# A change to a kernel

A Trainium2 kernel in Tile. Each change is traced through the code before it is run; then its result is given, and at the end why.

## The inputs

From the reference program:

~~~python
D_MODEL = 1024
BATCH = 1
SEQ = 512
DEPTH = 2
N_MIXERS = 4
RMS_EPS = 1e-6
LN_EPS = 1e-5
NEG_INF = -1e30
BIG = 1e9
D_FF = -(-8 * D_MODEL // (3 * 256)) * 256
CONV_WIDTH = 31
NSA_HEAD_DIM = 64
NSA_HEADS = D_MODEL // NSA_HEAD_DIM
NSA_KV_GROUPS = 4
NSA_CMP_BLOCK = 32
NSA_CMP_STRIDE = 16
NSA_SLC_BLOCK = 64
NSA_TOP_N = 16
NSA_LOCAL_BLOCKS = 2
NSA_WINDOW = 512
NSA_Q_CHUNK = 32
NSA_PROJ = NSA_HEADS * NSA_HEAD_DIM + 6 * NSA_KV_GROUPS * NSA_HEAD_DIM + 3 * NSA_HEADS
ROPE_THETA = 500000.0
ROPE_DIMS = NSA_HEAD_DIM // 4
S5_GROUP = 16
S5_STATE = 64
S5_N_GROUPS = D_MODEL // S5_GROUP
POOL_WINDOWS = (2, 4, 8, 16)
POOL_GROUP = D_MODEL // len(POOL_WINDOWS)
kernel_name = 'hybrid_conv_nsa_s5_pool_trunk'
~~~

The reference program's inputs, by name, type and shape:

~~~text
x: float32 [1, 512, 1024]
positions: int32 [512]
norm_mix: float32 [2, 1024]
norm_ffn: float32 [2, 1024]
ffn_w_in: float32 [2, 1024, 5632]
ffn_w_out: float32 [2, 2816, 1024]
conv_w_in: float32 [1, 1024, 2048]
conv_b_in: float32 [1, 2048]
conv_w_dw: float32 [1, 31, 1024]
conv_b_dw: float32 [1, 1024]
conv_ln_g: float32 [1, 1024]
conv_ln_b: float32 [1, 1024]
conv_w_out: float32 [1, 1024, 1024]
nsa_w_in: float32 [1, 1024, 2608]
nsa_q_gain: float32 [1, 64]
nsa_k_gain: float32 [1, 3, 64]
nsa_cmp_pos: float32 [1, 2, 32, 64]
nsa_cmp_w1: float32 [1, 2, 2048, 64]
nsa_cmp_b1: float32 [1, 2, 64]
nsa_cmp_w2: float32 [1, 2, 64, 64]
nsa_w_out: float32 [1, 1024, 1024]
s5_lam_re: float32 [0, 64, 64]
s5_lam_im: float32 [0, 64, 64]
s5_log_step: float32 [0, 64]
s5_b_re: float32 [0, 64, 64, 16]
s5_b_im: float32 [0, 64, 64, 16]
s5_c_re: float32 [0, 64, 16, 64]
s5_c_im: float32 [0, 64, 16, 64]
s5_d: float32 [0, 1024]
s5_w_glu: float32 [0, 1024, 2048]
s5_b_glu: float32 [0, 2048]
pool_w: float32 [0, 4, 256, 256]
pool_scale: float32 [0, 1024]
~~~

## The kernel

This version passes the check below. Parts that the changes do not touch are left out, as marked.

~~~python
import math
from contextlib import ExitStack
import numpy as np
import concourse.bass as bass
import concourse.tile as tile
from concourse import mybir
from concourse._compat import with_exitstack
F32 = mybir.dt.float32
F32R = mybir.dt.float32r
BF16 = mybir.dt.bfloat16
I32 = mybir.dt.int32
AF = mybir.ActivationFunctionType
ALU = mybir.AluOpType
AX = mybir.AxisListType
PSUM = bass.MemoryType.PSUM
P = 128
T = 512
D = 1024
NK = 8
# ... lines 20 to 22 left out
TAPS = 31
# ... lines 24 to 29 left out
V_BA, V_BG, V_BDW, V_LNG, V_LNB = 32, 40, 48, 56, 64
# ... lines 31 to 34 left out
C_CADD = 128
C_CMUL = C_CADD + 256
NCST = C_CMUL + 128
N_MASK = 0
N_VM = 128
N_SEL = N_VM + 256
N_ST = N_SEL + 64
N_E = N_ST + 12
NNSA = N_E + 768
DVE_CONV = (0, 2, 3)
POOL_CONV = (1,)
# ... lines 46 to 58 stand in the diff
WARM0 = 10
WARMS = {"t": 2, "r": 5}
ROOT_AT = (8, 21)
LOW_LAG = 3
QV_ORDER = (0, 1, 2, 3, 4, 5, 6, 7, 8, 9)
VW = (304, 256)
NSA_HOOKS = ("", "", "a", "b", "", "", "", "lc")
Q_MID = {0: ("oa", "kz"), 1: ("ob",), 2: ("k0", "k1", "cm", "kr"), 4: ("s2", "qz", "m", "v3"), 5: ("qr",),
         6: ("s3", "v4"), 7: ("s4", "v5")}
Q_END = {0: ("ka",), 1: ("kc",), 2: ("k2", "k3", "v2"), 3: ("k4", "k5"), 4: ("qa",), 5: ("o",),
         7: ("p", "p0")}
VHOOKS = (((("s5", "p1"), "z1", (), ("zr", "z2")), (("p4", "p5", "p6"), (), (), ()),
           ((), (), (), ("p2", "p3", "p7"))),
          (((), (), "S0", "S1"), ("S2", "S3", ("S4", "p8"), "S5"), ((), "S6", "S7", ())))
EVAC_V = ((1, 3), (1, 3))
ATT = {
    "PE": "S03 f2:2 f11:2 f10:2 a S00 S02 S13 C:2 b S01 c S10 f01:1 f00:1 O2:2 O1:2 O3:2 O0:2 d S12 S11",
    "DVE": "a b R12:1 R11:1 R03 Ef11:2 R00 r12:1 R02 Ef10:2 c r10:1 R01 R13 r02 R10 L:3 d r00",
    "ACT": "X13:1 Ef2:2 X12:1 a b X10:1 c H:3 X11:1 X03 X00 X02 X01 d Ef01:1 Ef00:1",
# ... lines 78 to 82 left out
FFN_H = ((1, 1), (2, 2))
NREG = 4
NST = NF - NREG
# ... lines 86 to 98 left out
OUT_SUMS = ((2, 3, (2,)), (3, 3, (2, 0)), (5, 3, (2, 0, 1)), (6, 0, (2,)))
# ... lines 100 to 105 left out
def _two_pi_pieces():
    rest, out = 2.0 * math.pi, []
    for _ in range(4):
# ... lines 109 to 116 left out
def trunk(ctx: ExitStack, tc: tile.TileContext, A, out):
    nc = tc.nc
    cst = ctx.enter_context(tc.tile_pool(name="cst", bufs=1))
    xp = ctx.enter_context(tc.tile_pool(name="xp", bufs=1))
    wp = ctx.enter_context(tc.tile_pool(name="wp", bufs=3))
    tp = ctx.enter_context(tc.tile_pool(name="tp", bufs=2))
    hx = [ExitStack()]
    hps = [hx[0].enter_context(tc.tile_pool(name="hp", bufs=1, reuse_waits="tile"))]
    cnt = [0]
    def nm(s):
        cnt[0] += 1
        return f"{s}_{cnt[0]}"
# ... lines 129 to 171 left out
    raws, raw_dma, split, los = {}, {}, {}, set()
    pin = {}
    def after(a, b):
        if b is not None:
            tc.add_manual_dep(a.ins, b.ins.name, mybir.DependencyInfo(
                mybir.DependencyClass.NoSync, mybir.DependencyReason.DATA), reason="order")
        return a
    state = {"next": 0, "end": 18}
    hold = [False]
# ... lines 181 to 184 left out
    def w_dma(i, eng=None):
        if i in raws or i >= len(units):
            return
        ap, cols = units[i]
        t = wp.tile([P, 1024], F32, tag="wr", name=f"wr{i}")
        raw_dma[i] = parted(after((eng or nc.sync).dma_start(t[:, :cols], ap), state.get("behind")))
        raws[i] = t
    def w_hi(i):
        if i in split or i >= len(units):
            return
        w_dma(i)
        cols = units[i][1]
        hi = wp.tile([P, 1024], F32R, tag="wh", name=f"wh{i}", bufs=2)
        lo = wp.tile([P, 1024], F32R, tag="wl", name=f"wl{i}", bufs=2)
        state["wh"] = parted(after(nc.scalar.activation(hi[:, :cols], raws[i][:, :cols], AF.Copy), pin.get(AF)))
        split[i] = (hi, lo)
    def w_lo(i=None):
        i = state["next"] if i is None else i
        if i in los or i not in split:
            return
        cols = units[i][1]
        hi, lo = split[i]
        parted(after(nc.vector.tensor_tensor(lo[:, :cols], raws[i][:, :cols], hi[:, :cols], ALU.subtract), pin.get(ALU)))
        los.add(i)
# ... lines 209 to 231 left out
    cb = cx0.enter_context(tc.tile_pool(name="cb", bufs=1, side="right"))
    ph = cb.tile([P, NPH], F32, name="ph")
# ... lines 234 to 239 left out
    def v(col, n=1):
        return vec[:, col:col + n]
    ones1 = cst.tile([P, 1], F32, name="ones1")
    nc.gpsimd.memset(ones1, 1.0 / D)
    onesb = cst.tile([P, P], F32, name="onesb")
# ... lines 245 to 248 left out
        held(nc.tensor.matmul(ps, wh, xh, start=first, stop=False))
        held(nc.tensor.matmul(ps, wh, xl, start=False, stop=False))
        held(nc.tensor.matmul(ps, wl, xh, start=False, stop=last))
# ... lines 252 to 256 left out
        for _ in range(3):
# ... lines 258 to 267 left out
    def warm(ps, n, behind=None):
        for _ in range(n):
            after(nc.tensor.matmul(ps.rearrange("p (a b) -> p a b", a=4), zb,
                                   zb[:, None, :].to_broadcast([P, 4, P]), start=True, stop=True), behind)
    hh, hl = [None] * NK, [None] * NK
    def split_hi(m, gcol):
        hh[m] = hps[0].tile([P, T], F32R, tag=f"hh{m}", name=nm(f"hh{m}"))
        parted(nc.scalar.activation(hh[m], x[m], AF.Copy, scale=v(gcol + m)))
    def split_lo(m, gcol):
        hl[m] = hps[0].tile([P, T], F32R, tag=f"hl{m}", name=nm(f"hl{m}"))
# ... lines 278 to 292 left out
        ps = pool.tile([P, T], F32, tag=tag, name=nm("ssq"))
# ... lines 294 to 300 left out
    def norm_b(r, pool, tag):
        ps2 = pool.tile([P, T], F32, tag=tag, name=nm("rbc"))
        for t in range(4):
            held(nc.tensor.matmul(ps2[:, t * P:(t + 1) * P], r[:, t:t + 1].to_broadcast([P, P]), ident,
                                  start=True, stop=True))
        R = tp.tile([P, T], F32, tag="Rb", name=nm("Rb"), bufs=1)
        nc.scalar.activation(R, ps2, AF.Copy)
        return R
    def proj_start(pool, tag, xh, xl, hooks=None, pre=None, low_last=False):
        hooks = hooks or {}
        pss = [pool.tile([P, T], F32, tag=tag, name=nm("pp")) for _ in range(4)]
        if pre:
            pre(0)
        for i in range(4):
            wh, wl = next_w()
            for k2 in range(2):
                k = 2 * i + k2
                if pre and k + 1 < NK:
                    pre(k + 1)
                for m in range(4):
                    c = slice(k2 * T + m * P, k2 * T + (m + 1) * P)
                    if low_last:
                        first, last = k == 0, k == NK - 1
                        kept = tc.keep_in_program_order
                        kept(nc.tensor.matmul(pss[m], wh[:, c], xh[k], start=first, stop=False))
                        kept(nc.tensor.matmul(pss[m], wl[:, c], xh[k], start=False, stop=False))
                        if m < 3:
                            continue
                        for n in range(4):
                            c = slice(k2 * T + n * P, k2 * T + (n + 1) * P)
                            kept(nc.tensor.matmul(pss[n], wh[:, c], xl[k], start=False, stop=last))
                        continue
                    mm3(pss[m], wh[:, c], wl[:, c], xh[k], xl[k], k == 0, k == NK - 1)
                    if (k, m) in hooks:
                        hooks[k, m]()
                if k2 == 0:
                    w_lo()
# ... lines 338 to 362 stand in the diff
                kept = tc.keep_in_program_order
                kept(nc.tensor.matmul(ps, wh[:, c], xh[k], start=k == 0, stop=False))
                kept(nc.tensor.matmul(ps, wh[:, c], xl[k], start=False, stop=False))
                kept(nc.tensor.matmul(ps, wl[:, c], xh[k], start=False, stop=k == NK - 1))
            else:
                mm3(ps, wh[:, c], wl[:, c], xh[k], xl[k], k == 0, k == NK - 1)
            if k == 3:
                w_lo()
                if mid:
                    mid()
        return ps
    angles = [tc.dram_tile([P, T], F32, name=nm("angle")) for _ in range(2)]
    def rope_tables(new, follow):
        pos = new(I32)
        pf, n, sinT, cosT = (new(F32) for _ in range(4))
# ... lines 378 to 381 left out
        yield lambda: follow(nc.gpsimd.dma_start(pos, A["positions"].partition_broadcast(P)))
        yield g("tensor_copy", pf, pos)
        yield g("tensor_scalar", pf, pf, v(V_INVF), None, ALU.mult)
        yield g("tensor_scalar", n, pf, 1.0 / (2.0 * math.pi), big, ALU.mult, ALU.add)
        yield g("tensor_scalar", n, n, -big, None, ALU.add)
        for c in _two_pi_pieces():
            yield g("scalar_tensor_tensor", pf, n, -c, pf, ALU.mult, ALU.add)
        yield g("tensor_scalar", pf, pf, lim, -lim, ALU.min, ALU.max)
        yield lambda: (follow(nc.scalar.activation(sinT, pf, AF.Sin)), follow(nc.scalar.activation(n, pf, AF.Abs)),
                       follow(nc.scalar.activation(cosT, n, AF.Sin, bias=halfpi, scale=-1.0)))
        yield g("tensor_scalar", sinT, sinT, v(V_SGN), None, ALU.mult)
        yield lambda: (nc.gpsimd.dma_start(angles[0], cosT), nc.gpsimd.dma_start(angles[1], sinT))
    def conv_module():
        with ExitStack() as cx:
            cp = cx.enter_context(tc.tile_pool(name="cp", bufs=1, side="right"))
            ct = cx.enter_context(tc.tile_pool(name="ct", bufs=2, side="right"))
            pa = cx.enter_context(tc.tile_pool(name="pa", bufs=1, space=PSUM))
            px = ExitStack()
            pm = px.enter_context(tc.tile_pool(name="pm", bufs=4, space=PSUM))
            pc = px.enter_context(tc.tile_pool(name="pc", bufs=2, space=PSUM))
            warm(pc.tile([P, T], F32, tag="pc", name="warm"), WARM0)
            u = [cp.tile([P, 32 + T], F32, tag=f"u{i}", name=f"u{i}") for i in range(NK)]
            for i in range(NK):
                nc.gpsimd.memset(u[i][:, :32], 0.0)
            vch = [t[:, 32:] for t in u]
            vt = [None] * NK
            band = {}
            def load_band(j):
                t = cp.tile([P, 320, 16], F32, tag="bd", bufs=BAND_BUFS, name=f"bd{j}")
                for h in range(2):
                    tc.keep_in_program_order(nc.gpsimd.dma_start(t[:, 160 * h:160 * h + 160], A["bands"][j, :, 160 * h:160 * h + 160]))
                band[j] = t
            pend = [pm.tile([P, T], F32, tag="pm", name=nm("pp")) for _ in range(2)]
            pe = tc.keep_in_program_order
            hold[0] = True
            def square(k):
                pe(nc.scalar.activation(vch[k], x[k], AF.Square))
            def gather(a, b):
                pe(nc.vector.tensor_tensor(vch[a], vch[a], vch[b], ALU.add))
            for i in range(NK // 2):
                a, b = 2 * i, 2 * i + 1
                split_hi(a, V_NM0)
                if i == 3:
                    split_hi(b, V_NM0)
                    w_hi(i)
                else:
                    w_hi(i)
                    split_hi(b, V_NM0)
                split_lo(a, V_NM0)
                if i == 3:
                    split_lo(b, V_NM0)
                    w_lo(i)
                else:
                    w_lo(i)
                    split_lo(b, V_NM0)
                state["next"] += 1
                for k in range(i, i + 4):
                    w_dma(k)
                if i == 2:
                    load_tables()
                wh, wl = split[i]
                for w, z, k in (((wh, hh, a), (wh, hl, a), (wl, hh, a), (wh, hh, b), (wl, hh, b), (wh, hl, b)) if i < 3
                                else ((wh, hh, a), (wh, hh, b), (wh, hl, a), (wh, hl, b), (wl, hh, a), (wl, hh, b))):
                    for m in range(2):
                        c = slice(k % 2 * 256 + m * P, k % 2 * 256 + (m + 1) * P)
                        pe(nc.tensor.matmul(pend[m], w[:, c], z[k], start=k == 0 and w is wh and z is hh,
                                            stop=k == NK - 1 and z is (hh if w is wl else None) and i == 3))
            for k in range(6):
                square(k)
            w_hi(4)
            square(6)
            square(7)
            w_hi(5)
# ... lines 455 to 458 left out
            gather(0, 4)
            w_lo(4)
            gather(0, 6)
            gather(0, 7)
            w_lo(5)
            hold[0] = False
            acc = vch[0]
            held = ct.tile([P, 1], F32, name="held", bufs=1)
            tc.keep_in_program_order(nc.gpsimd.tensor_copy(held, hl[NK - 1][:, :1]))
            for n in range(BAND_BUFS):
                load_band(n)
# ... lines 470 to 535 stand in the diff
                        taps.pop(0)()
            def views():
                z = tc.dram_tile([8, P, 64], F32, name=nm("swap"))
                return z.rearrange("r p t -> p r t"), z.rearrange("r (c g) t -> (r c) g t", g=8)
            def conv_pe_load(i):
# ... lines 541 to 585 stand in the diff
            def ln_shift(i):
# ... lines 587 to 615 stand in the diff
                ce, q, n = sh["g", PE_CONV[j]]
                for g0 in range(0, 8, n):
# ... lines 618 to 626 stand in the diff
                ps = pm.tile([P, 4, 2, 2, 32], F32, tag="pm", name="lnrt")
                for b in range(4):
                    w = nc.tensor.transpose(ps[:, b].rearrange("p a b c -> p (a b c)"),
                                            rows[:, 2 * b:2 * b + 2].rearrange("p a t -> p (a t)"), ident)
                last["pe"] = w
                st = sh["st"] = ct.tile([P, 2, 4], F32, name="st4", bufs=1)
                nc.vector.tensor_reduce(st, ps[:, :, :, :, 0].rearrange("p t h e -> p e t h"), AX.X, ALU.add)
            def ln_rows():
                red = ct.tile([P, 64], F32, name="red", bufs=1)
                nc.vector.tensor_reduce(red, sh["G"].rearrange("p g t -> p t g"), AX.X, ALU.add)
                ps = pa.tile([P, 8], F32, tag="pst", name="lnpt", bufs=1)
                for o in range(2):
                    w = nc.tensor.matmul(ps[64 * o:64 * o + 64], red, ph[:, 32 + 8 * o:40 + 8 * o], start=True, stop=True)
                st = sh["st"]
                nc.vector.tensor_tensor(st, st, ps.rearrange("p (e b) -> p e b", e=2), ALU.add)
                mean, msq = st[:, 0], st[:, 1]
                def spread(z, tag):
                    pb = pa.tile([P, T], F32, tag=tag, name=nm("lnb"), bufs=1)
                    for b in range(4):
                        w = nc.tensor.matmul(by_phase(pb)[:, 2 * b:2 * b + 2], z[:, b:b + 1].to_broadcast([P, P]),
# ... lines 647 to 649 left out
                warm(sh["w"], WARMS["t"], w)
                var = ct.tile([P, 4], F32, name="var4", bufs=1)
                nc.vector.scalar_tensor_tensor(var, mean, -1.0, mean, ALU.mult, ALU.mult)
                nc.vector.tensor_tensor(var, var, msq, ALU.add)
                nc.vector.tensor_scalar(var, var, 0.0, LN_EPS, ALU.max, ALU.add)
                t = ct.tile([P, 4], F32, name="sd4", bufs=1)
                rs = ct.tile([P, 4], F32, name="rs4", bufs=1)
                nc.scalar.activation(t, var, AF.Sqrt)
                nc.vector.reciprocal(rs, t)
                nc.vector.scalar_tensor_tensor(t, rs, -0.5, rs, ALU.mult, ALU.mult)
                nc.vector.tensor_tensor(t, t, var, ALU.mult)
                sh["end"] = nc.vector.scalar_tensor_tensor(rs, t, 1.5, rs, ALU.add, ALU.mult)
                rb, w = spread(rs, "pa")
# ... lines 663 to 728 stand in the diff
            w_lo(18)
            rs, mr = ln_rows()
            px.close()
            po = cx.enter_context(tc.tile_pool(name="po", bufs=6, space=PSUM, reuse_waits="tile"))
            ah, al = [], []
            chain = {sh["end"].ins.engine: sh["end"]}
            def kept(z):
                chain[z.ins.engine] = after(z, chain.get(z.ins.engine))
                return z
            def ln_low(i):
                h_, l_, y = box[i]
                kept(nc.vector.tensor_tensor(l_, y, h_, ALU.subtract))
            def ln_out(i):
                if i in PE_CONV:
                    vch[i] = cp.tile([P, T], F32, tag="c", bufs=4, name=f"c{i}")
                    kept(nc.vector.tensor_tensor(by_phase(vch[i]), vt[i], by_phase(mr), ALU.subtract))
                else:
                    kept(nc.vector.tensor_tensor(vch[i], vch[i], mr, ALU.subtract))
                pin[ALU] = kept(nc.vector.tensor_tensor(vch[i], vch[i], rs, ALU.mult))
                y = ct.tile([P, T], F32, tag="A", bufs=3, name=f"lny{i}")
                if i == 0:
                    box["a"] = [cp.tile([P, NK, T], F32R, tag="bd", bufs=BAND_BUFS, name=f"a{s}") for s in range(2)]
                h_, l_ = (z[:, i, :] for z in box["a"])
                for z in (h_, y):
                    pin[AF] = kept(nc.scalar.activation(z, vch[i], AF.Silu, scale=v(V_LNG + i), bias=v(V_LNB + i)))
                box[i] = h_, l_, y
                ah.append(h_)
                al.append(l_)
                if i:
                    ln_low(i - 1)
                if i == NK - 1:
                    ln_low(i)
            box = {}
            pss = proj_start(po, "po", ah, al, pre=ln_out, low_last=True)
            state["behind"] = None
            pin.clear()
            acc = new_acc()
            follow = dict(chain) | {last["pool"].ins.engine: last["pool"]}
            def table(dt):
                return cp.tile([P, 8, 68], dt, tag="uf", bufs=len(PE_CONV), name=nm("tab")).rearrange(
                    "p a b -> p (a b)")[:, :T]
            tables = list(rope_tables(table, lambda z: after(z, follow[z.ins.engine])))
            for m in range(NK):
                ps = pss[m] if m < 4 else proj_tile(po, "po", ah, al)
                nc.vector.tensor_tensor(x[m], x[m], ps, ALU.add)
                finish_x(m, V_NF0, acc, nc.vector)
                for _ in range(3 if m > 2 else 0):
                    if tables:
                        tables.pop(0)()
            assert not tables
        return acc
    def ffn(acc, gnext, layer):
        gcol = (V_NF0, V_NF1)[layer]
        H = T // 2
        pe = tc.keep_in_program_order
        with ExitStack() as cx:
            fp = cx.enter_context(tc.tile_pool(name="fp", bufs=1, side="right", reuse_waits="tile"))
            ft = cx.enter_context(tc.tile_pool(name="ft", bufs=1, side="right", reuse_waits="tile"))
            pm = cx.enter_context(tc.tile_pool(name="fpm", bufs=6, space=PSUM, reuse_waits="tile"))
            pa = cx.enter_context(tc.tile_pool(name="fpa", bufs=2, space=PSUM, reuse_waits="tile"))
            so = cx.enter_context(tc.tile_pool(name="so", bufs=1, side="right", reuse_waits="tile"))
# ... lines 790 to 793 left out
            def norm_1():
                with tc.high_priority(offset=200):
                    box["r"] = norm_a(acc, pa, "pa")
                pin[ALU] = state["root"]
            def norm_2():
                box["R"] = norm_b(box["r"], pa, "pa")
            hold[0] = "pe"
            pss = proj_start(pm, "pm", hh, hl, {FFN_H[0]: norm_1, FFN_H[1]: norm_2})
            hold[0] = False
            pin.clear()
            R = box["R"]
# ... lines 805 to 818 left out
                    ys[f] = hps[0].tile([P, T], F32, tag=f"h{'hl'[k // NK]}{k % NK}", name=nm("y"))
# ... lines 820 to 856 left out
            S, S2, raw, part = {}, {}, {}, {}
# ... lines 858 to 864 left out
            def s_base(k, u, eng=None):
                p, q_, _ = OUT_SUMS[k]
                n = "S6" if p == 6 else "S"
                if k == 0 and u < 3:
                    sums[n, u] = so.tile([P, 2 * T], F32, tag="S", bufs=3, name=nm("So"))[:, :UC]
# ... lines 870 to 872 left out
            def s_more(k, u):
                p, _, qs = OUT_SUMS[k]
                pe(nc.gpsimd.dma_start(sums["S6" if p == 6 else "S", u], quarter(layer, qs[-1], u)[0], accum_op=ALU.add))
            def s_pre(n):
                if n < NST:
                    S[n] = so.tile([P, 2 * T], F32, tag="S", bufs=3, name=nm("S"))
# ... lines 879 to 906 left out
            def block(ps, w, k, o, wide, first, last):
                wh, wl = w
# ... lines 909 to 924 left out
            def bank():
                return pm.tile([P, T], F32, tag="pm", name=nm("st"))
# ... lines 927 to 942 left out
            def pair(n, prev):
                q = dict(n=n, a=bank())
                last = n == NST - 1
# ... lines 946 to 992 left out
                    mids.append(proj_tile(pm, "pm", fixed=True))
# ... lines 994 to 1006 left out
            hps[0] = hx[0].enter_context(tc.tile_pool(name="hp", bufs=1, reuse_waits="tile"))
# ... lines 1008 to 1013 left out
            pss, w = {}, next_w(False)
            def plain(w, blocks, k0=0):
                wh, wl = w
                for k, (m, f) in enumerate(blocks, k0):
                    if m not in pss:
                        pss[m] = bank() if m < 3 else pa.tile([P, T], F32, tag="pa", name=nm("st"))
# ... lines 1020 to 1033 left out
            def half(h, i, t):
# ... lines 1035 to 1069 left out
                hi = wp.tile([P, 1024], F32R, tag="wh", name=nm("soh"), bufs=2)
                lo = wp.tile([P, 1024], F32R, tag="wl", name=nm("sol"), bufs=2)
                pe(nc.scalar.activation(hi[:, :n], z, AF.Copy))
                return (hi, lo), lambda: pe(nc.vector.tensor_tensor(lo[:, :n], z, hi[:, :n], ALU.subtract))
            AD, B = {}, {}
# ... lines 1075 to 1101 left out
            todo = {}
            def at(key, *fs):
                todo.setdefault(key, []).extend(fs)
# ... lines 1105 to 1190 left out
    def nsa(acc, gnext):
# ... lines 1192 to 1199 left out
        def pool(cxx, name, bufs, **kw):
            return cxx.enter_context(tc.tile_pool(name=name, bufs=bufs, **kw))
# ... lines 1202 to 1232 left out
        def rs_a(ps, spread=True):
# ... lines 1234 to 1246 left out
            pt = p2.tile([P, 4, n], F32, tag="p2", name=nm("qat"))
# ... lines 1248 to 1265 left out
            py = p2.tile([P, T], F32, tag="p2", name=nm("qyt"))
# ... lines 1267 to 1277 left out
        p2 = pool(p2x, "ap2", 3, space=PSUM, reuse_waits="tile")
# ... lines 1279 to 1289 left out
        kr = [qk.tile([P, 16, 2, 32], F32, tag="S", name=f"kr{c}", bufs=3) for c in range(2)]
# ... lines 1291 to 1299 left out
        box = {}
        def norm_1():
            box["r"] = norm_a(acc, p2, "p2", epsa)
        def norm_2():
            box["R"] = norm_b(box["r"], p2, "p2")
# ... lines 1305 to 1311 left out
        pss = proj_start(px, "px", hh, hl, nsa_hooks())
        rt, R = box["r"], box["R"]
        def to_cmp(c, a):
            return kr[c][:, :, a, :].rearrange("p q n -> p n q")
        def cmp_move(c):
            kb[c] = qk.tile([P, 8, 2, 66], F32, tag="S", name=f"kb{c}", bufs=3)
            for par in range(2):
                nc.gpsimd.dma_start(kb[c][:, :, par, 64:], A["cpos"][:, c])
                for o in range(2):
                    src = kr[c][par * 64:par * 64 + 64].rearrange("p (q o) a n -> p q o (a n)", o=2)[:, :, o, :]
# ... lines 1322 to 1408 left out
            z = p2.tile([P, 65], F32, tag="p2", name=nm("z"))
# ... lines 1410 to 1435 left out
                pks = [p2.tile([P, DH], F32, tag="p2", name=nm("pk")) for _ in range(1 + c)]
# ... lines 1437 to 1465 left out
        fixed = [False]
        def kept(z):
            return tc.keep_in_program_order(z) if fixed[0] else z
        def q_pair(p):
# ... lines 1470 to 1484 left out
            def low(jj):
                z = own["l", jj] = qk.tile([P, T], F32R, tag="q2", name=nm("ql"), bufs=Q2B)
                kept(nc.vector.tensor_tensor(z, oT[2 * p + jj], own["h", jj], ALU.subtract))
                S = qk.tile([P, 1088], F32R, tag="S", name=nm("St"), bufs=3)
# ... lines 1489 to 1527 left out
            def sums():
# ... lines 1529 to 1532 left out
                r0 = 2 * (p % 2)
# ... lines 1534 to 1544 left out
            def part_hi():
                ph = q3[1].tile([P, T], F32R, tag="pch", name=nm("pch"))
                kept(nc.scalar.activation(ph, box["pct"], AF.Copy))
                pcT[p] = (ph,)
            def part_lo():
                ph, = pcT[p]
# ... lines 1551 to 1605 left out
        gates = ap_.tile([P, 4, 48], F32, name="gates")
        def v_mm(hf, wn, pst, k0, n, w, hooks):
            wh, wl = wn
            both = w > 256
            for t in range(4):
                for k in range(k0, k0 + n):
# ... lines 1612 to 1614 left out
                    sp = k == NK - 1 and (both or t % 2 == 1)
# ... lines 1616 to 1621 left out
                ends = hf == 0 and k0 + n == NK
# ... lines 1623 to 1668 left out
        def run(*zs):
            for z in zs:
                if isinstance(z, tuple):
                    run(*z)
                elif z in extra:
                    extra[z]()
# ... lines 1675 to 1681 left out
        def sigm():
            g2 = gates.rearrange("p a b -> p (a b)")
# ... lines 1684 to 1704 left out
        pv = pool(pvx, "apv", 1, space=PSUM, **rw)
# ... lines 1706 to 1709 left out
        def begin(j, par, br):
            n = 2 * j + br - 1
            U = dict(j=j, par=par, br=br)
# ... lines 1713 to 1715 left out
        def rows(U, t):
            if t == 0:
                return U["P0"]
            if "P" not in U:
                U["P"] = q3[(2 * U["j"] + U["br"] - 1) % 2].tile([P, 1280 - P], F32, tag="Pm", name=nm("Pm"), bufs=2)
            return U["P"][:, offs(t):offs(t) + P * (t + 1)]
        n_s = [0]
        def score_mm(U, t, V=None):
# ... lines 1724 to 1727 left out
            ps = pS[len(pS) > 1 and n_s[0] % 3 == 0].tile([P, T], F32, tag="S", name=nm("S"))
# ... lines 1729 to 1737 left out
        def score_max(U, t, V=None):
            for u in (U, V) if t == 0 else (U,):
                kept(nc.vector.tensor_tensor_reduce(rows(u, t), u.pop(("ps", t)), mask[:, T - P * (t + 1):],
                                                    rq[u["j"] // 4][:, t, 2 * (u["j"] % 4) + u["par"]:][:, :1],
                                                    3e38, ALU.add, ALU.min, u["mx"][:, t:t + 1]))
        def score_exp(U, t, V=None):
# ... lines 1744 to 1769 left out
            pt = box[f] = p2.tile([P, T], F32, tag="p2", name=nm("T"))
# ... lines 1771 to 1787 left out
        def compressed(j):
            o = ob[j] = (p2, pO)[j % 2].tile([P, T], F32, tag="O", name=nm("O"), bufs=1)
            o_left[j] = 8
            ph, pl = pcT[j // 2]
# ... lines 1792 to 1813 left out
        U = {}
# ... lines 1815 to 1821 left out
        def core(work):
# ... lines 1823 to 1830 left out
            for w in range(1, last_w + 1):
                for e, q in ATT.items():
                    for z in q.split():
                        z, _, lag = z.partition(":")
# ... lines 1835 to 1915 left out
        pvs = [pv.tile([P, T], F32, name=nm("pv")) for _ in range(2)]
# ... lines 1917 to 1923 left out
        fixed[0] = hold[0] = True
# ... lines 1925 to 1932 left out
        fixed[0] = hold[0] = False
# ... lines 1934 to 1978 left out
    ph = np.zeros((P, NPH), np.float32)
# ... lines 1980 to 2013 left out
        o["ph"][:, PH_B + 8 * n:PH_B + 8 * n + 8] = np.tile(bdw[i], (8, 1))
# ... lines 2015 to 2020 left out
        for ph in range(8):
# ... lines 2022 to 2047 left out
        gate, up = t[r::2], t[r + 1::2]
# ... lines 2049 to 2090 left out
~~~

## The check

Each version is built for the chip and then run in the instruction-level simulator with its race detector on. The run must end, and the outputs must be finite and agree with the reference within bounds. A version can fail by a data race, a semaphore race, a deadlock, NaN or inf, wrong values, a read of memory that it has not written, or a refusal by the build. The simulator fills memory that was never written with NaN and refuses most reads of bytes that still belong to an earlier tile. Tile gives a tile its slot at its first write; tiles of one tag take their slots in the order in which the code first writes them, while other ready work may be reordered; a deadlock over slots is found when the kernel is built. The race detector takes semaphore waits and drains, with what follows from them, as order. Queue order serves between TensorE's matmuls and transposes, except in the row-tile case below; on another engine it does not order a compute instruction's write after an earlier compute instruction's read, whatever the distance. It also counts as data races, when nothing orders them, two engines on one PSUM bank and 32-partition quadrant, reads included; two matmuls from different row tiles of one tiling mode into one bank and quadrant; and two Pool instructions in which different Q7 cores both read or both write the same 16 partitions, the cores being counted from each operand's start partition. A wait on an engine's compute instruction covers its earlier compute instructions. Most reads of SBUF or PSUM bytes last written under another tensor's name are refused, padding included.

## Change 1, to the kernel above

~~~diff
--- before.py
+++ after.py
@@ -46,13 +46,19 @@
 PE_CONV = (4, 5, 6, 7)
 SHARED = {2: 9, 3: 13}
 SHIFTED = (3,)
-TAPS_AT = {2: (4, 3), 3: (4, 3), 4: (4, 3), 5: (4, 3), 6: (4, 3), 7: (4, 3)}
 LN_ORDER = (0, 1, 2, 3)
 BAND_BUFS = 3
 SPLIT = {7: 2}
 EH = 2
-CONV_AT = {4: ("s", "d3"), 6: ("n0",), 7: ("n1", "c4"),
-           8: ("w", "c5", "c6", "p", "m0", "m1", "g0", "g1", "n2", "n3", "c7", "m2", "m3", "t", "g2", "g3")}
+TILES = {
+    3: "W D1 w D3",
+    4: "G W H w S U A4 D3", 5: "W A3 D2 w D4",
+    6: "G W H w S U A4 D3", 7: "W A3 D2 w D4",
+    8: "G W H w S U p2 p3 A4 D3", 9: "W A3 D2 w D4",
+    10: "G W H w S U A4 D3", 11: "W s A3 D2 w b D4",
+    12: "G W H w S U A4 D3", 13: "W A3 D2 w D4 c4",
+    14: "G W H w S U A4 e4 D3 l3", 15: "W n0 A3 D2 w D4"}
+TAIL = ("W G H S U w c5 A4 D3 e5 c6 n1 D6 A4 D1 e6 B j2 n2 m0 m1 g0 g1 c7 D3 c7.1 A4 D3 e7 c7.2 e7.1 D2 j3 n3 c7.3 e7.2 e7.3 B m2 m3 t g2 g3")
 NLN = len(LN_ORDER)
 PH_B = 48
 NPH = PH_B + 8 * len(PE_CONV)
@@ -338,25 +344,10 @@
                 if k in hooks:
                     hooks[k]()
         return pss
-    def proj_tile(pool, tag, xh=None, xl=None, mid=None, fixed=False, each=None):
+    def proj_tile(pool, tag, xh=None, xl=None, mid=None, fixed=False):
         xh, xl = xh or hh, xl or hl
         ps = pool.tile([P, T], F32, tag=tag, name=nm("pp"))
         wh, wl = next_w()
-        if fixed == "lag":
-            todo = []
-            for k in range(NK + LOW_LAG):
-                if k >= LOW_LAG:
-                    todo.append((wl, xh, k - LOW_LAG))
-                if k < NK:
-                    todo += [(wh, xh, k), (wh, xl, k)]
-            for n, (w, z, k) in enumerate(todo):
-                tc.keep_in_program_order(nc.tensor.matmul(ps, w[:, k * P:(k + 1) * P], z[k], start=n == 0,
-                                                          stop=n == len(todo) - 1))
-                if n == len(todo) // 2:
-                    w_lo()
-                if each:
-                    each(n + 1)
-            return ps
         for k in range(NK):
             c = slice(k * P, (k + 1) * P)
             if fixed:
@@ -470,66 +461,98 @@
             R = None
             last = {}
             def norm_1():
-                hold[0] = True
                 last["r"] = norm_a(acc, pa, "pa")
-                hold[0] = False
             def norm_2():
                 nonlocal R
-                hold[0] = True
                 R = norm_b(last["r"], pa, "pa")
-                hold[0] = False
-            def glu(i, pA, pG):
-                gr = ct.tile([P, T], F32, tag="A", bufs=3, name=f"gr{i}")
-                y = nc.vector.tensor_tensor(gr, pG, R, ALU.mult)
-                last["glu_act"] = nc.scalar.activation(gr, gr, AF.Sigmoid, bias=v(V_BG + i))
-                ar = pA
-                after(nc.vector.tensor_tensor(ar, pA, R, ALU.mult), y)
+            pss = {}
+            gates = {}
+            def tile(n, each=None):
+                ps = pss[n] = pm.tile([P, T], F32, tag="pm", name=nm("pp"))
+                wh, wl = split[n + 2]
+                todo = []
+                for k in range(NK + LOW_LAG):
+                    if k >= LOW_LAG:
+                        todo.append((wl, hh, k - LOW_LAG))
+                    if k < NK:
+                        todo += [(wh, hh, k), (wh, hl, k)]
+                for m, (w, z, k) in enumerate(todo):
+                    pe(nc.tensor.matmul(ps, w[:, k * P:(k + 1) * P], z[k], start=m == 0, stop=m == len(todo) - 1))
+                    if each:
+                        each(m + 1)
+            def gate(i):
+                gates[i] = ct.tile([P, T], F32, tag="A", bufs=3, name=f"gr{i}")
+                pe(nc.vector.tensor_tensor(gates[i], pss[2 * i + 1], R, ALU.mult))
+            def sigmoid(i):
+                pe(nc.scalar.activation(gates[i], gates[i], AF.Sigmoid, bias=v(V_BG + i)))
+            def linear(i):
+                pe(nc.vector.tensor_tensor(pss[2 * i], pss[2 * i], R, ALU.mult))
+            def gated(i):
+                ar, gr = pss[2 * i], gates[i]
                 if i in PE_CONV:
                     dst = u[i][:, 32:].rearrange("p (r t) -> p t r", r=8)
                     ar, gr = (z.rearrange("p (t r) -> p t r", r=8) for z in (ar, gr))
                 else:
                     dst = u[i][:, 32:]
-                last["glu"] = nc.vector.scalar_tensor_tensor(dst, ar, v(V_BA + i), gr, ALU.add, ALU.mult)
+                pe(nc.vector.scalar_tensor_tensor(dst, ar, v(V_BA + i), gr, ALU.add, ALU.mult))
+                if i in PE_CONV:
+                    ups[i] = conv_pe_load(i)
+                elif i in POOL_CONV:
+                    conv_pool(i)
             def wtap(i, j):
                 return wdw[:, i * TAPS + j:i * TAPS + j + 1]
             def conv_dve(i):
-                c = pc.tile([P, T], F32, tag="pc", name=f"cv{i}")
+                n = TAPS - SHARED.get(i, 0)
+                c = [pc.tile([P, T], F32, tag="pc", name=f"cv{i}{e}") for e in range(2)]
+                src = lambda j: u[i][:, 2 + j:2 + j + T]
                 if i in SHIFTED:
                     b = ct.tile([P, T], F32, tag="ptap", name=nm("bs"), bufs=1)
-                    nc.scalar.activation(b, sh["s"], AF.Identity, scale=-1.0, bias=v(V_BDW + i))
-                    z = nc.vector.scalar_tensor_tensor(c, u[i][:, 2:2 + T], wtap(i, 0), b, ALU.mult, ALU.add)
+                    pe(nc.scalar.activation(b, sh["s"], AF.Identity, scale=-1.0, bias=v(V_BDW + i)))
+                    pe(nc.vector.scalar_tensor_tensor(c[0], src(0), wtap(i, 0), b, ALU.mult, ALU.add))
                 else:
-                    z = nc.vector.tensor_scalar(c, u[i][:, 2:2 + T], wtap(i, 0), v(V_BDW + i), ALU.mult, ALU.add)
-                after(z, last.get("dve"))
-                n = TAPS - SHARED.get(i, 0)
-                for j in range(1, n):
-                    dst = vch[i] if j == TAPS - 1 else c
-                    last["dve"] = nc.vector.scalar_tensor_tensor(dst, u[i][:, 2 + j:2 + j + T], wtap(i, j), c,
-                                                                 ALU.mult, ALU.add)
-                if i in SHARED:
-                    parts[i] = c
+                    pe(nc.vector.tensor_scalar(c[0], src(0), wtap(i, 0), v(V_BDW + i), ALU.mult, ALU.add))
+                yield
+                pe(nc.vector.tensor_scalar(c[1], src(1), wtap(i, 1), None, ALU.mult))
+                yield
+                half = ct.tile([P, T], F32, tag="half", name=f"half{i}", bufs=1)
+                end = (n - 2) // 2 * 2 + 1
+                for j in range(2, n):
+                    dst = half if j == end else vch[i] if j == TAPS - 1 else c[j % 2]
+                    pe(nc.vector.scalar_tensor_tensor(dst, src(j), wtap(i, j), c[j % 2], ALU.mult, ALU.add))
+                    yield
+                    if j == (n - 2 if n == TAPS else n - 1):
+                        pe(nc.vector.tensor_tensor(c[0], c[0], half, ALU.add))
+                        yield
+                parts[i] = c[0]
                 vt[i] = vch[i]
+            def conv_dve_all():
+                for i in DVE_CONV:
+                    yield from conv_dve(i)
+            dve_taps = conv_dve_all()
             taps, parts = [], {}
             def conv_pool(i, j0=0):
-                c = cp.tile([P, T], F32, tag="pacc", bufs=2, name=nm("pv"))
+                box = {}
                 whole = i in POOL_CONV
                 def one(j):
+                    if j == j0:
+                        box["c"] = cp.tile([P, T], F32, tag="pacc", bufs=2, name=nm("pv"))
+                    c = box["c"]
                     z = c if j == j0 else ct.tile([P, T], F32, tag="tap", bufs=4, name=nm("tap"))
                     src, w = u[i][:, 2 + j:2 + j + T], wtap(i, j)
                     if j == j0 and whole:
-                        y = nc.scalar.activation(z, src, AF.Identity, scale=w, bias=v(V_BDW + i))
+                        pe(nc.scalar.activation(z, src, AF.Identity, scale=w, bias=v(V_BDW + i)))
                     else:
-                        y = nc.scalar.activation(z, src, AF.Copy, scale=w)
-                    for z_ in (last.get("tap"), last.get("glu_act"), state["wh"]):
-                        after(y, z_)
-                    last["tap"] = y
+                        pe(nc.scalar.activation(z, src, AF.Copy, scale=w))
                     if j > j0:
                         dst = vch[i] if whole and j == TAPS - 1 else c
-                        last["pool"] = after(nc.gpsimd.tensor_tensor(dst, c, z, ALU.add), last.get("pool"))
+                        last["pool"] = pe(nc.gpsimd.tensor_tensor(dst, c, z, ALU.add))
                     if j == TAPS - 1 and not whole:
-                        after(nc.vector.tensor_tensor(vch[i], parts[i], c, ALU.add), last.get("uf"))
+                        ends[i] = c
                 taps.extend(lambda j=j: one(j) for j in range(j0, TAPS))
                 vt[i] = vch[i]
+            ends = {}
+            def join(i):
+                pe(nc.vector.tensor_tensor(vch[i], parts[i], ends[i], ALU.add))
             def some_taps(n):
                 for _ in range(n):
                     if taps:
@@ -541,45 +564,50 @@
                 f = cp.tile([P, 8, 68], F32, tag="uf", bufs=len(PE_CONV), name=f"uf{i}")
                 nc.gpsimd.memset(f[:, :, :4], 0.0)
                 chan, phase = views()
-                nc.sync.dma_start(chan, u[i][:, 32:].rearrange("p (r t) -> p r t", r=8))
-                last["load"] = nc.sync.dma_start(f[:, :, 4:], phase)
+                pe(nc.sync.dma_start(chan, u[i][:, 32:].rearrange("p (r t) -> p r t", r=8)))
+                last["load"] = pe(nc.sync.dma_start(f[:, :, 4:], phase))
                 return f
             backs = []
             def send_backs():
                 while backs:
-                    last["back"] = after(nc.sync.dma_start(*backs.pop(0)), last["load"])
-            def conv_pe(j, i, f):
-                ce = f[:, :, 4:]
-                chan, phase = views()
-                nb = cp.tile([P, 8, 64], F32, tag="c", bufs=4, name=f"nb{i}")
-                nc.gpsimd.tensor_tensor(
-                    nb, ph[:, PH_B + 8 * j:PH_B + 8 * j + 8].unsqueeze(2).to_broadcast([P, 8, 64]),
-                    sh["sp"][:, None, :].to_broadcast([P, 8, 64]), ALU.subtract)
+                    last["back"] = pe(nc.sync.dma_start(*backs.pop(0)))
+            def bias(j):
+                nb[j] = cp.tile([P, 8, 64], F32, tag="c", bufs=4, name=f"nb{j}")
+                pe(nc.gpsimd.tensor_tensor(
+                    nb[j], ph[:, PH_B + 8 * j:PH_B + 8 * j + 8].unsqueeze(2).to_broadcast([P, 8, 64]),
+                    sh["sp"][:, None, :].to_broadcast([P, 8, 64]), ALU.subtract))
+            nb, cps, ways = {}, {}, {}
+            def conv_pe(j, i, f, part=0):
                 n = SPLIT.get(i, 8)
-                for g0 in range(0, 8, n):
-                    ps = pm.tile([P, n, 64], F32, tag="pm", name=f"cpe{i}")
+                for g0 in (n * part,):
+                    ps = cps[i, g0] = pm.tile([P, n, 64], F32, tag="pm", name=f"cpe{i}")
                     for g in range(n):
                         for s in range(5):
                             for e in range(EH):
                                 m = 8 // EH
                                 b = (5 * (g0 + g) + s) * 8 + m * e
                                 w = band[j][:, b:b + m, :].rearrange("p a b -> p (a b)")
-                                last["conv"] = nc.tensor.matmul(
+                                pe(nc.tensor.matmul(
                                     ps[e * 64:e * 64 + 16 * m, g, :], w, f[:, g0 + g, 4 - s:68 - s],
-                                    start=s == 0, stop=s == 4)
+                                    start=s == 0, stop=s == 4))
+            def conv_out(j, i, f, part=0):
+                ce = f[:, :, 4:]
+                n = SPLIT.get(i, 8)
+                if part == 0:
+                    ways[i] = views()
+                chan, phase = ways[i]
+                for g0 in (n * part,):
                     gs = slice(g0, g0 + n)
-                    z = last["uf"] = nc.vector.tensor_tensor(ce[:, gs], ps, nb[:, gs], ALU.add)
-                    nc.sync.dma_start(phase[:, gs], ce[:, gs])
-                    y = nc.scalar.activation(nb[:, gs], ce[:, gs], AF.Square)
+                    z = pe(nc.vector.tensor_tensor(ce[:, gs], cps[i, g0], nb[j][:, gs], ALU.add))
+                    pe(nc.sync.dma_start(phase[:, gs], ce[:, gs]))
+                    y = pe(nc.scalar.activation(nb[j][:, gs], ce[:, gs], AF.Square))
                     if j == len(PE_CONV) - 1 and g0 == 0:
                         last["evac"] = {ALU: z, AF: y}
-                if j + BAND_BUFS < len(PE_CONV):
-                    load_band(j + BAND_BUFS)
+                if n * (part + 1) < 8:
+                    return
                 vt[i] = u[i][:, 32:].rearrange("p (r t) -> p r t", r=8)
                 backs.append((vt[i], chan))
-                if len(ups) == len(PE_CONV):
-                    send_backs()
-                sh["g", i] = ce, nb, n
+                sh["g", i] = ce, nb[j], n
             sh = {}
             def by_phase(z):
                 return z.rearrange("p (t r) -> p r t", r=8)
@@ -587,29 +615,27 @@
                 ps = pa.tile([P, T], F32, tag="pa", name="shift")
                 few = ct.tile([P, P], F32, name="few", bufs=1)
                 nc.gpsimd.memset(few, 1.0 / P)
-                nc.tensor.matmul(ps, few, vt[i], start=True, stop=True)
+                pe(nc.tensor.matmul(ps, few, vt[i], start=True, stop=True))
                 s = ps
                 s2 = cp.tile([P, 8, 64], F32, tag="c", bufs=4, name="s2")[:16]
-                nc.scalar.activation(s2, by_phase(ps[:16]), AF.Copy)
+                pe(nc.scalar.activation(s2, by_phase(ps[:16]), AF.Copy))
                 z = tc.dram_tile([8, 16, 64], F32, name=nm("swap"))
-                nc.sync.dma_start(z.rearrange("r c t -> c r t"), s2)
+                pe(nc.sync.dma_start(z.rearrange("r c t -> c r t"), s2))
                 sp = cp.tile([P, 64], F32, name="sp")
-                nc.sync.dma_start(sp, z.rearrange("r c t -> (r c) t"))
+                pe(nc.sync.dma_start(sp, z.rearrange("r c t -> (r c) t")))
                 sh["s"], sh["sp"] = s, sp
             def ln_stat(i):
                 if i not in SHIFTED:
-                    after(nc.vector.tensor_tensor(vch[i], vt[i], sh["s"], ALU.subtract), last["glu"])
+                    pe(nc.vector.tensor_tensor(vch[i], vt[i], sh["s"], ALU.subtract))
                 q = ct.tile([P, T], F32, tag="A", name=f"lsq{i}", bufs=3)
-                z = nc.scalar.activation(q, vch[i], AF.Square)
-                after(z, last["glu_act"])
+                pe(nc.scalar.activation(q, vch[i], AF.Square))
                 return q
             def ln_sum(n, q):
                 if n == 0:
                     sh["ps"] = pa.tile([P, T], F32, tag="pst", name="lnst", bufs=1)
                 for e, z in enumerate((vch[LN_ORDER[n]], q)):
                     r0 = 64 * (n % 2) + 32 * e
-                    z = nc.tensor.matmul(sh["ps"][r0:r0 + 32], onesb[:, :32], z, start=n < 2, stop=n >= NLN - 2)
-                    last["pe"] = after(z, last["conv"])
+                    last["pe"] = pe(nc.tensor.matmul(sh["ps"][r0:r0 + 32], onesb[:, :32], z, start=n < 2, stop=n >= NLN - 2))
             def ph_sum(j):
                 if j == 0:
                     sh["G"] = pm.tile([P, 8, 64], F32, tag="pm", name="lng")
@@ -618,9 +644,8 @@
                     gs = slice(g0, g0 + n)
                     for e, z in enumerate((ce, q)):
                         r0 = 64 * (j % 2) + 32 * e
-                        z = nc.tensor.matmul(sh["G"][r0:r0 + 32, gs], ph[:, :32], z[:, gs], start=j < 2,
-                                             stop=j >= len(PE_CONV) - 2 and g0 + n == 8)
-                        last["pe"] = after(z, last["conv"])
+                        last["pe"] = pe(nc.tensor.matmul(sh["G"][r0:r0 + 32, gs], ph[:, :32], z[:, gs], start=j < 2,
+                                                         stop=j >= len(PE_CONV) - 2 and g0 + n == 8))
             def ln_tok():
                 rows = ct.tile([P, 8, 64], F32, tag="ptap", name="rows", bufs=1)
                 nc.scalar.activation(rows, by_phase(sh["ps"]), AF.Copy)
@@ -663,66 +688,77 @@
                 warm(sh["w"], WARMS["r"], w)
                 return rb, mb
             ups = {}
-            def after_glu(i):
-                if i in PE_CONV:
-                    ups[i] = conv_pe_load(i)
-                else:
-                    if i in POOL_CONV:
-                        conv_pool(i)
-                        return
-                    if i not in SHIFTED:
-                        conv_on_v(i)
-            def conv_on_v(i):
-                with tc.high_priority(offset=-100000):
-                    conv_dve(i)
-                if i in SHARED:
-                    conv_pool(i, TAPS - SHARED[i])
-            def at(i):
-                for z in CONV_AT.get(i, ()):
-                    if z == "s":
+            def run(tokens, n):
+                for t in tokens.split():
+                    t, _, part = t.partition(".")
+                    z, k, part = t[0], int(t[1:] or -1), int(part or 0)
+                    i = n // 2 - 1
+                    if z == "W":
+                        w_hi(n + 3)
+                    elif z == "w":
+                        w_lo(n + 3)
+                        if n < 15:
+                            w_dma(n + 6)
+                    elif z == "G":
+                        gate(i)
+                    elif z == "S":
+                        sigmoid(i)
+                    elif z == "H":
+                        linear(i)
+                    elif z == "U":
+                        gated(i)
+                    elif z == "A":
+                        some_taps(k)
+                    elif z == "D":
+                        for _ in range(k):
+                            if next(dve_taps, 0) == 0:
+                                break
+                    elif z == "s":
                         ln_shift(LN_ORDER[0])
+                    elif z == "b":
+                        for j in range(len(PE_CONV)):
+                            bias(j)
+                    elif z == "j":
+                        join(k)
                     elif z == "p":
-                        some_taps(len(taps))
-                    elif z[0] == "d":
-                        conv_on_v(int(z[1:]))
+                        conv_pool(k, TAPS - SHARED[k])
+                    elif z == "r":
+                        for m in range(18, 21):
+                            w_dma(m)
+                    elif z == "c":
+                        conv_pe(PE_CONV.index(k), k, ups[k], part)
+                    elif z == "l":
+                        load_band(k)
+                    elif z == "e":
+                        conv_out(PE_CONV.index(k), k, ups[k], part)
+                    elif z == "B":
+                        send_backs()
+                    elif z == "n":
+                        sh["n", k] = ln_stat(LN_ORDER[k])
+                    elif z == "m":
+                        ln_sum(k, sh["n", k])
+                    elif z == "g":
+                        ph_sum(k)
                     elif z == "t":
                         ln_tok()
-                    elif z == "w":
-                        sh["w"] = pc.tile([P, T], F32, tag="pc", name="warm")
-                    elif z[0] == "n":
-                        sh[z] = ln_stat(LN_ORDER[int(z[1:])])
-                    elif z[0] == "m":
-                        ln_sum(int(z[1:]), sh["n" + z[1:]])
-                    elif z[0] == "g":
-                        ph_sum(int(z[1:]))
                     else:
-                        c = int(z[1:])
-                        conv_pe(PE_CONV.index(c), c, ups[c])
-            for i in range(1, NK):
-                def gated():
-                    glu(i - 1, *pend)
-                    after_glu(i - 1)
-                def norms(n):
-                    if n == ROOT_AT[0]:
-                        norm_1()
-                    if n == ROOT_AT[1]:
-                        norm_2()
-                        gated()
-                pA = proj_tile(pm, "pm", each=norms if i == 1 else None, fixed="lag" if i == 1 else False)
-                if i > 1:
-                    gated()
-                some_taps(TAPS_AT.get(i, (0, 0))[0])
-                pG = proj_tile(pm, "pm", fixed="lag" if i == 1 else False)
-                some_taps(TAPS_AT.get(i, (0, 0))[1])
-                pend = (pA, pG)
-                at(i)
-            glu(NK - 1, *pend)
-            after_glu(NK - 1)
+                        raise ValueError(t)
+            def norms(n):
+                if n == ROOT_AT[0]:
+                    norm_1()
+                if n == ROOT_AT[1]:
+                    norm_2()
+                    run("G S H U", 2)
+            pss.update(enumerate(pend))
+            hold[0] = True
+            for n in range(2, 2 * NK):
+                tile(n, norms if n == 2 else None)
+                run(TILES.get(n, ""), n)
+            state["next"] = 18
             state["end"] = len(units)
-            for k in range(18, 21):
-                w_dma(k)
-                after(raw_dma[k], last["load"])
-            at(8)
+            run(TAIL, 2 * NK)
+            hold[0] = False
+            sh["w"] = pc.tile([P, T], F32, tag="pc", name="warm")
             state["behind"] = last["back"]
             pin.update(last["evac"])
             w_hi(18)
~~~

### Trace

1. Hunks in order.
 - Constants: `TAPS_AT` and `CONV_AT` go; `TILES` and `TAIL` come as token schedules.
 - `proj_tile` loses `each` and "lag"; a local `tile(n)` takes that work, on tag `pm`.
 - `glu` becomes `gate`, `sigmoid`, `linear`, `gated` (tags `A`, `pm`, `u`).
 - `conv_dve` becomes a generator with two accumulators of tag `pc` and a new SBUF tile `half`; the final add moves to `join`.
 - `conv_pool` allocates lazily. `conv_pe` splits into `bias`, `conv_pe`, `conv_out` (tags `c`, `pm`).
 - Stat and sum helpers change `after` into `pe`, and the shift helper's bare matmul, activation and DMA calls go through `pe`.
 - `run` interprets tokens and the new driver loop replaces the old one.

2. PSUM budget. `pa` has bufs=1 with tags `pa` and `pst`, two banks; `pm` has 4; `pc` has 2. That is all 8 banks of the partition, as the Trainium skill's PSUM page counts them. The change adds no PSUM tag, so space holds; `pc` has two slots.

3. Weights. `tile(n)` reads `split[n + 2]`. Tiles 2 and 3 use splits 4 and 5, made before. At n=3 "W" makes 6 for tile 4; a middle trip, n=8, makes 11 for tile 9; n=15 makes 18, and `TAIL` with n=16 makes 19. With `wh` bufs=2, split 18 needs split 16, last read by tile 14, already issued. The later `w_hi(18)` and `w_lo(18)` return at once. The first DMA of units 7 and 8 may lie in left-out lines; `w_hi` calls `w_dma(i)` in any case.

4. The `pm` rotation. `pend` and tiles 2, 3 fill four slots. Is tile 4's slot free? `norms` runs "G S H U" with n=2, so i=0, and `gated(0)` is the last reader of `pss[0]`, while `gate(0)` was that of `pss[1]`; both precede tile 4 in the code. At n=4, i=1 reads `pss[2]` and `pss[3]`. `cpe4` at n=13 sits beside 12 and 13; tile 14 is the fourth. Then "G..U" at n=14 frees 12 and 13, and "e4" frees `cpe4`. In `TAIL` tiles 14 and 15 go at "U" before "c5". From "g0" `lng` stays; beside it are at most three `cpe7` parts. No blockage here.

5. Pool taps. `gated(1)` at n=4 queues 31; "p2 p3" at n=8 queue 9 and 13, 53 in all. Pops: 4, 7, 11, 14, 18, 21, 25, 28, 32, 35, 39, 42 through n=15, then 46, 50 and 54 in `TAIL`. `ends[2]` is set at pop 40, before "j2"; `ends[3]` at pop 53, before "j3". No KeyError at trace time.

6. Generator lengths. For i=0, n=31: two opening instructions, j=2..30 is 29, and one merge: 32. `end` = 29//2*2+1 = 29, so j=29 goes to `half`, the merge follows at j == n-2 = 29, and j=30 writes `vch[0]`. For i=2, n=31-9=22: `end`=21; 2+20+1 = 23. For i=3, n=18: `end`=17; 2+16+1 = 19. The total is 74. Sums are right: even and odd taps are accumulated apart and joined once. `half` is SBUF and `c[0]` PSUM, so the merge has one PSUM input, which is legal for VectorE.

7. Running count of D tokens: n=3 gives 4; n=4: 7; 5: 13; 6: 16; 7: 22; 8: 25; 9: 31; 10: 34; 11: 40; 12: 43; 13: 49; 14: 52; 15: 58. `TAIL`: 61, 67, 68, then "j2", then 71, 74, and D2 runs off the end.
 Is `vt[0]` set for "s" at n=11? It is set on resuming after instruction 32, hence by the 33rd call, at n=10. Is `sh["s"]` there for conv 3's first instruction, number 56? Number 56 falls in n=15, after "s". Both close.

8. The `pc` rotation. First writes in code order: the early `warm`, `cv00`, `cv01`, `cv20`, `cv21`, `cv30`, `cv31`, the late `warm`. Numbers 33 and 34 write `cv20` and `cv21`; conv 0's last reads are 30 for `cv01` and 32 for `cv00`, so both slots are free by then. Conv 2 spans numbers 33 to 55. `cv21` is last read by number 54 (j=21 into `half`). `cv20` is updated by 55, and `parts[i] = c[0]` keeps it alive, because `join` reads it:
 `pe(nc.vector.tensor_tensor(vch[i], parts[i], ends[i], ALU.add))`.
 So `cv20` is released only after `join(2)`.

9. What does conv 3 need before that? Number 56 writes `cv30`; it takes the slot of `cv21`, released. Number 57, `pe(nc.vector.tensor_scalar(c[1], src(1), wtap(i, 1), None, ALU.mult))`, is the first write of `cv31`. The two slots then hold `cv20` and `cv30`. `cv30` is live to `join(3)`, so only `cv20` could give way, and its release waits on `join(2)`.

10. Where is `join(2)`? Number 57 is issued in "D4" at n=15 (calls 55 to 58). "j2" stands in `TAIL` after call 68. Could the scheduler hoist `join(2)` above 57? Both go through `pe`, which is `tc.keep_in_program_order`, and both are on `nc.vector`. Its queue order places 57 ahead of the join. Thus 57 waits for a slot, the slot waits for `join(2)`, and `join(2)` waits for 57. No third slot exists: `pc` is opened with `bufs=2` and that line is unchanged. The old `conv_dve` used one `pc` tile per convolution, which is why two were enough before.

11. Remaining places. Tag `c` has four slots: `s2`, `nb0..3` makes five, but `s2` is released by the DMA in `ln_shift`, which needs nothing from the biases' later readers; Pool merely waits. `rows` and `bs` share `ptap`, used in turn. `conv_out` finds `nb[0]` from "b" at n=11 and `cps` from "c4" at n=13. None of these fails earlier than the slot cycle.

12. Weighing. The cycle over `pc` holds on every schedule that honours the kept order, and it is met while slots are allocated, during the build and before any simulated race or value could appear. The forecast is a deadlock found at the build, with `cv31` waiting for the slot of `cv20`.

Verdict before the run: it deadlocks (chance of passing: 5 in 100).

### Result

The version deadlocked.

~~~text
DeadlockException: Deadlock detected!
Tile cv31_1100 (needed by I-1104, InstTensorScalarPtr from kernel.py::515) is waiting for a slot of tag 'pc' of pool 'pc' (bufs=2); all of that tag's slots are held by cv20_742, cv30_1099.
If the tiles on a line above must be live at the same time, raise bufs= for their tag or give some of them another tag.
  line 2122, in kernel: with tile.TileContext(nc, schedule_with_timeline_sim=True) as tc:
~~~

## Trying a fix

Steps 8 to 10 found this. In the message `cv31_1100`, number 57, waits on I-1104 for a slot of `pc`; `cv20_742` is held for the later `join(2)` and `cv30_1099` for `join(3)`. The partial sum has to leave PSUM at the merge; `half` already exists.

~~~diff
--- before.py
+++ after.py
@@ -522,7 +522,7 @@
                     yield
                     if j == (n - 2 if n == TAPS else n - 1):
-                        pe(nc.vector.tensor_tensor(c[0], c[0], half, ALU.add))
+                        pe(nc.vector.tensor_tensor(half if i in SHARED else c[0], c[0], half, ALU.add))
                         yield
-                parts[i] = c[0]
+                parts[i] = half
                 vt[i] = vch[i]
             def conv_dve_all():
~~~

`cv20` now ends at number 55, before 57 asks for a slot. The single `half` slot is held until `join(2)`, after call 68; `half3` is first written at number 73, so no new cycle forms. Convolution 0 still merges into `c[0]`. Each merge has one PSUM input and each join none. No memory is added. What remains is a race or slot fault later in the long new schedule that the deadlock hid. Chance of passing: 77 in 100.

The patched version passed the check.

In the message, I-1104 is itself number 57: it is the instruction that needs `cv31_1100` and waits for a slot of `pc`, so number 57 does not wait on I-1104. The pass confirms that one `half` slot serves all three VectorE convolutions and that `join` works on an SBUF partial sum; the patched version was not run on a chip. The patch cures the fault for the check and adds no kept order. It gives up nothing of the schedule: the tokens stand as written. Placing "j2" between calls 56 and 57 at n=15 would also break the cycle, since `ends[2]` is set by then, so the partial sum did not have to leave PSUM at the merge; no run tested that order.

## Why change 1 failed

The deciding rule comes from the message and the code: a slot is released only after its tile's last use, here a read, and a reader kept behind the waiting write on the same engine cannot release it. The earlier passing kernel also had two `pc` slots and kept `parts[i] = c`, but it used one tile per convolution, so a partial sum that waited for its Pool half left a slot for the next convolution.

On a chip. The build stops while the instructions are being ordered, so no program exists and nothing reaches a chip.

The trace in hindsight. The cause was the real one. Steps 8 to 10 decided it, and they hold: `join(2)` is the last reader, number 57 falls in "D4" at n=15, and the kept order puts the join behind it. Step 10 rests on `keep_in_program_order` binding the two VectorE instructions, which the deadlock bears out. Step 3 leaves the first DMAs of units 7 and 8 to unseen lines, then closes them by `w_hi`. The patched version's pass shows that the deadlock hid no second fault that the check finds.

To carry over. When a loop body takes more tiles of a tag and one is kept for a later join, follow the kept order and check that the last use of the kept tile neither stands behind nor depends on the first write that needs its slot. Otherwise that last use can be placed earlier, or the tile can get another slot or tag, or its value can move elsewhere first.
